# A change to a kernel

A Trainium2 kernel in raw Bass. Each change is traced through the code before it is run; then its result is given, and at the end why.

## The inputs

From the reference program:

~~~python
D_MODEL = 1024
BATCH = 1
SEQ = 1024
DEPTH = 2
N_MIXERS = 4
EPS = 1e-6
D_FF = -(-8 * D_MODEL // (3 * 256)) * 256
GLA_HEADS = 4
GLA_DK = D_MODEL // (2 * GLA_HEADS)
GLA_DV = D_MODEL // GLA_HEADS
GLA_GATE_RANK = 16
GLA_TAU = 16.0
GLA_CHUNK = 64
GLA_IN = 2 * GLA_HEADS * GLA_DK + 2 * GLA_HEADS * GLA_DV + GLA_GATE_RANK
GMLP_D_FFN = 6 * D_MODEL
GMLP_HALF = GMLP_D_FFN // 2
GMLP_GROUPS = 8
GMLP_CHUNK = 128
CONV_WIDTH = 31
NSA_HEADS = 16
NSA_KV_HEADS = 4
NSA_HEAD_DIM = D_MODEL // NSA_HEADS
NSA_CMP_BLOCK = 32
NSA_CMP_STRIDE = 16
NSA_CMP_HIDDEN = 256
NSA_SEL_BLOCK = 64
NSA_TOP_N = 16
NSA_WINDOW = 512
NSA_Q_BLOCK = 128
NSA_IN = NSA_HEADS * NSA_HEAD_DIM + 6 * NSA_KV_HEADS * NSA_HEAD_DIM + 3 * NSA_HEADS
kernel_name = 'hybrid_gla_gmlp_conformer_nsa_trunk'
~~~

The reference program's inputs, by name, type and shape:

~~~text
x: float32 [1, 1024, 1024]
norm_mix: float32 [2, 1024]
norm_ffn: float32 [2, 1024]
norm_final: float32 [1024]
w_ffn_gate: float32 [2, 1024, 2816]
w_ffn_up: float32 [2, 1024, 2816]
w_ffn_down: float32 [2, 2816, 1024]
a_w_in: float32 [1, 1024, 3088]
a_w_gate2: float32 [1, 16, 512]
a_b_gate: float32 [1, 512]
a_g_norm: float32 [1, 256]
a_w_out: float32 [1, 1024, 1024]
b_w_in: float32 [1, 1024, 6144]
b_b_in: float32 [1, 6144]
b_ln_g: float32 [1, 3072]
b_ln_b: float32 [1, 3072]
b_w_s: float32 [1, 8, 128, 128]
b_b_s: float32 [1, 8, 128]
b_w_out: float32 [1, 3072, 1024]
c_w_pw1: float32 [0, 1024, 2048]
c_b_pw1: float32 [0, 2048]
c_w_dw: float32 [0, 31, 1024]
c_b_dw: float32 [0, 1024]
c_ln_g: float32 [0, 1024]
c_ln_b: float32 [0, 1024]
c_w_pw2: float32 [0, 1024, 1024]
c_b_pw2: float32 [0, 1024]
d_w_in: float32 [0, 1024, 2608]
d_pe_k: float32 [0, 32, 64]
d_w_ck1: float32 [0, 2048, 256]
d_w_ck2: float32 [0, 256, 64]
d_pe_v: float32 [0, 32, 64]
d_w_cv1: float32 [0, 2048, 256]
d_w_cv2: float32 [0, 256, 64]
d_w_out: float32 [0, 1024, 1024]
~~~

## The kernel

This version passes the check below. Parts that the changes do not touch are left out, as marked.

~~~python
from contextlib import ExitStack
import numpy as np
import concourse.bass as bass
from concourse import mybir
F32 = mybir.dt.float32
FR = mybir.dt.float32r
U8 = mybir.dt.uint8
ALU = mybir.AluOpType
ACT = mybir.ActivationFunctionType
P = 128
EPS = 1e-6
BANK = 512
# ... lines 13 to 16 left out
class WeightBlocks:
    def __init__(self, phases):
        self.phase, self.slot, self.landed, self.before = {}, [], [], []
        value, last = [0] * STAGES, [0] * STAGES
# ... lines 21 to 29 left out
    def at(self, name, i, b):
        first, per = self.phase[name]
        if isinstance(i, int):
            n = first + per * i + b
            return self.slot[n], self.landed[n], n + 1, self.before[n]
        n = first + per + b
# ... lines 36 to 38 left out
def trunk_kernel(nc, x, norm_mix, norm_ffn, norm_final, w_ffn_gate, w_ffn_up, w_ffn_down,
                 a_w_in, a_w_gate2, a_b_gate, a_g_norm, a_w_out,
                 b_w_in, b_b_in, b_ln_g, b_ln_b, b_w_s, b_b_s, b_w_out,
                 level_masks, causal_matrix, identity, out):
    _, S, D = x.shape
    F = w_ffn_gate.shape[2]
    KT = D // P
    TT = S // P
    HALVES = S // BANK
    H = GLA_HEADS
    DK, DV = D // (2 * H), D // H
    RANK = a_w_gate2.shape[1]
    o_k, o_v, o_g, o_a = H * DK, 2 * H * DK, 2 * H * DK + H * DV, 2 * H * DK + 2 * H * DV
    CH = P
    E = b_w_out.shape[1]
    G = b_w_s.shape[1]
    GC = E // G
    GE = GC // P
    FC = 256
    FT = FC // P
    FSTEPS = F // FC
    assert (KT, TT, HALVES, GE, FT) == (8, 8, 2, 3, 2) and F % FC == 0 and DK == P
# ... lines 61 to 64 left out
    al_d = nc.dram_tensor("a_lr_scratch", (RANK, S), F32).ap()
    u_d = nc.dram_tensor("gmlp_v_scratch", (G, TT, P, GC), F32).ap()
    ring4 = [b % STAGES for b in range(12)]
    blocks = WeightBlocks([
        ("gla", 1, [1] * 64, ring4[:8] * 8),
        ("ffn0", FSTEPS, [2] * 8 + [1] * 4, ring4),
        ("gv", G // 2, [1] * 16, ring4[:8] * 2),
        ("gp", G, [1] * 14, ring4 + [0, 1]),
        ("ffn1", FSTEPS, [2] * 8 + [1] * 4, ring4)])
    with ExitStack() as top:
# ... lines 75 to 80 left out
        ps = top.enter_context(nc.psum_tensor("ps", [P, 8, BANK], F32))
# ... lines 82 to 89 left out
        eps_col = sb("eps_col", [P, 1])
        tick = sb("tick", [P, 1])
        causal = sb("causal", [P, P])
        stats = sb("stats", [P, 5, 3, TT])
        gla = ExitStack()
        def ga(name, shape, dt=F32):
            return make(gla, name, shape, dt)
        early = ExitStack()
        x_in = make(early, "x_in", [P, 2, D])
        xn0 = make(early, "xn0", [P, 2, D])
        x_more = make(early, "x_more", [P, 2, D])
        mask_stage = make(early, "mask_stage", [P, len(LEVELS) + 1, CH])
        al_sb = make(early, "al_sb", [RANK, S])
        wa_stage = make(early, "wa_stage", [P, KT, RANK])
        wa_hi = make(early, "wa_hi", [P, KT, RANK], FR)
        wa_lo = make(early, "wa_lo", [P, KT, RANK], FR)
        evac = make(early, "evac", [P, 4, BANK])
        early.close()
# ... lines 108 to 114 stand in the diff
        zbuf = ga("zbuf", [P, 2, H * CH])
        att = ga("att", [P, H, CH])
        q_dec = ga("q_dec", [P, H, CH])
        k_dec = ga("k_dec", [P, H, CH])
        k_dec_t = ga("k_dec_t", [P, H, CH])
        v_sb = ga("v_sb", [P, D])
        y_hi = ga("y_hi", [P, KT, CH], FR)
        y_lo = ga("y_lo", [P, KT, CH], FR)
        g_sb = ga("g_sb", [P, D])
        soft = ga("soft", [P, H * DK])
# ... lines 125 to 133 stand in the diff
        w_lo_more = ga("w_lo_more", [P, 8 * 2 * BANK - RING], FR)
        gla.close()
        resid = sb("resid", [P, TT, D])
        work = sb("work", [P, 2, D])
        ffn = ExitStack()
        h_hi = make(ffn, "h_hi", [P, FT, S], FR)
        h_lo = make(ffn, "h_lo", [P, FT, S], FR)
        prod = make(ffn, "prod", [P, 2, BANK])
        ffn.close()
        m_hi = sb("m_hi", [P, GE, S], FR)
        m_lo = sb("m_lo", [P, GE, S], FR)
        vn = sb("vn", [P, TT, GC])
# ... lines 146 to 157 left out
        const_ld, wa_ld, wa_hi_done, wa_lo_done, consts_set = (
            sem(n) for n in ("const_ld", "wa_ld", "wa_hi_done", "wa_lo_done", "consts_set"))
# ... lines 160 to 167 left out
        al_ld, xc_ld, qk_ld, v_ld, y_moved = (sem(n) for n in ("al_ld", "xc_ld", "qk_ld", "v_ld", "y_moved"))
        z_ready, g_ready, cum_ready, y_turned, level_ready, k_turned, o_ready, s_ready = (
            sem(n) for n in ("z_ready", "g_ready", "cum_ready", "y_turned", "level_ready", "k_turned",
# ... lines 171 to 196 left out
        def wait(eng, s, value):
            if not isinstance(value, int) or value > 0:
# ... lines 199 to 227 left out
        def src_ffn(layer, i, b):
            if b < 8:
                cols = bass.ds(i * FC, FC)
                return [(0, FC, w_ffn_gate[layer, b * P:(b + 1) * P, cols]),
                        (FC, FC, w_ffn_up[layer, b * P:(b + 1) * P, cols])]
# ... lines 233 to 242 left out
        def src(name, i, b):
            if name == "gla":
# ... lines 245 to 247 left out
            if name == "gp":
                return src_gp(i, b)
            return src_ffn(int(name[-1]), i, b)
        def place(name, b):
            if name == "gla":
# ... lines 253 to 255 left out
            if name == "gp":
                return at_gp(b), (GC if b < 8 else BANK)
            return at_ffn(b), BANK
        def load_block(sp, name, i, b):
            slot, _, _, before = blocks.at(name, i, b)
            wait(sp, w_lo_done, before)
            for col, n, source in src(name, i, b):
                sp.dma_start(stage[:, slot, col:col + n], source).then_inc(staged[slot], 16)
        def gla_used(m):
            if m < 4:
                return proj_ready, 8 * (m + 1)
            return (g_ready, 2 * NC - 5 + m) if m < 6 else (ao_ready, TT * (m - 5))
        def cut_hi(act, name, i, b, used):
            slot, landed, _, _ = blocks.at(name, i, b)
            at, n = place(name, b)
            wait(act, staged[slot], landed)
            if used is not None:
                wait(act, used[0], used[1])
            nc.scalar.activation(w_hi(at, n), stage[:, slot, 0:n], ACT.Copy).then_inc(w_hi_done, 1)
        def cut_lo(pool, name, i, b):
            slot, _, count, _ = blocks.at(name, i, b)
            at, n = place(name, b)
            wait(pool, w_hi_done, count)
            nc.gpsimd.tensor_tensor(w_lo(at, n), stage[:, slot, 0:n], f32(w_hi(at, n)),
                                    ALU.subtract).then_inc(w_lo_done, 1)
# ... lines 281 to 286 left out
        def norm_square(act, n, t, source, slot):
# ... lines 288 to 290 left out
            nc.scalar.activation(stats[:, n, 1, t:t + 1], stats[:, n, 0, t:t + 1], ACT.Sqrt,
                                 bias=eps_col[:, 0:1], scale=1.0 / D).then_inc(rooted[n], 1)
# ... lines 293 to 328 left out
        q_all, k_all = qk_flat[:, 0:H * CH], qk_flat[:, H * CH:2 * H * CH]
        NL = len(LEVELS)
        NC = S // CH
# ... lines 332 to 339 left out
        def _(sp):
# ... lines 341 to 346 left out
            sp.dma_start(ident[:, :], identity).then_inc(const_ld, 16)
            load_block(sp, "gla", 0, 0)
            load_x(2)
            load_block(sp, "gla", 0, 1)
            load_x(3)
            for b in range(2, 6):
                load_block(sp, "gla", 0, b)
            load_x(4)
            load_block(sp, "gla", 0, 6)
            load_block(sp, "gla", 0, 7)
            for t in range(5, TT):
                load_x(t)
            sp.dma_start(wa_stage[:, :, :], a_w_in[0, :, o_a:o_a + RANK].rearrange("(k p) r -> p k r", p=P)
                         ).then_inc(wa_ld, 16)
# ... lines 361 to 372 stand in the diff
                elif which == "qk":
                    sp.dma_start(qk[:, :, :], qk_d[:, :, cols].rearrange("h p t -> p h t")).then_inc(qk_ld, 16)
                else:
                    sp.dma_start(v_sb[:, :], v_d[cols, :]).then_inc(v_ld, 16)
            for m in range(4):
                if m == 2:
                    sp.wait_ge(al_copied, HALVES)
                    sp.dma_start(al_d, al_sb[:, :]).then_inc(al_stored, 16)
                if m == 3:
# ... lines 382 to 387 stand in the diff
                    if j < 4:
                        load_block(sp, "gla", 0, 8 * (m + 1) + 2 * j)
                        load_block(sp, "gla", 0, 8 * (m + 1) + 2 * j + 1)
                    q = 8 * m + j
                    if m % 2 == 0:
                        sp.wait_ge(qk_copied, 8 * (m // 2) + j + 1)
                        dst = qk_d[(m // 2) * H + j % H, :, half(j // H)]
                    else:
                        sp.wait_ge(v_copied, 8 * (m // 2) + j + 1)
                        dst = v_d[tile(j), half(m // 2)]
                    sp.dma_start(dst, evac[:, q % 4, :]).then_inc(evac_stored[q % 4], 16)
                    if q == 25:
# ... lines 400 to 410 stand in the diff
                sp.wait_ge(y_lo_done, of(c, 2, 2))
                cols = bass.ds(col, CH)
                sp.dma_start(f32(x_hi[:, :, cols]), f32(y_hi[:, :, :])).then_inc(y_moved, 16)
                sp.dma_start(f32(x_lo[:, :, cols]), f32(y_lo[:, :, :])).then_inc(y_moved, 16)
            def chunk(c, last):
                before, after = at((c - 1) * CH), at((c + 1) * CH)
                if not isinstance(c, int) or c > 0:
                    move_y(c - 1, before)
                if not last:
                    sp.wait_ge(g_ready, of(c, 2, 2))
                    if not isinstance(c, int) or c < NC - 2:
                        chunk_loads((c + 2) * CH, "al")
                    chunk_loads(after, "xc")
                    sp.wait_ge(qk_decayed, of(c, 2, 2))
                    sp.wait_ge(z_done, of(c, NL, NL))
                    sp.wait_ge(level_ready, of(c, NL + 1, 1))
                    chunk_loads(after, "qk")
                    sp.wait_ge(s_ready, of(c, 2, 2))
# ... lines 429 to 442 stand in the diff
            residual(1)
            sp.wait_ge(qk_decayed, 2 * NC - 1)
# ... lines 445 to 452 stand in the diff
            for b in range(56, 60):
                load_block(sp, "gla", 0, b)
            move_y(NC - 1, (NC - 1) * CH)
            for b in range(60, 64):
                load_block(sp, "gla", 0, b)
            sp.wait_ge(normed[0], TT)
            sp.dma_start(gain_bc[:, :], norm_ffn[0].partition_broadcast(P)).then_inc(gain_ld, 16)
            for b in range(8):
                load_block(sp, "ffn0", 0, b)
            def ffn_loads(layer):
                name = f"ffn{layer}"
                def step(i, last):
                    for b in range(8, 12):
                        load_block(sp, name, i, b)
                    if not last:
                        for b in range(8):
                            load_block(sp, name, i + 1, b)
# ... lines 470 to 473 left out
            for b in range(8):
                load_block(sp, "gv", 0, b)
# ... lines 476 to 479 left out
            def gv(i, last):
                for par in range(2):
                    for j in range(4):
                        if par == 0:
                            load_block(sp, "gv", i, 8 + 2 * j)
                            load_block(sp, "gv", i, 8 + 2 * j + 1)
                        elif not last:
                            load_block(sp, "gv", i + 1, 2 * j)
                            load_block(sp, "gv", i + 1, 2 * j + 1)
                        else:
                            load_block(sp, "gp", 0, 2 * j)
                            load_block(sp, "gp", 0, 2 * j + 1)
# ... lines 492 to 509 left out
            def v_loads(g):
# ... lines 511 to 514 left out
                cols = bass.ds(g * GC, GC)
                sp.dma_start(ln_g_bc[:, :], b_ln_g[0, cols].partition_broadcast(P)).then_inc(ln_ld, 16)
                sp.dma_start(ln_b_bc[:, :], b_ln_b[0, cols].partition_broadcast(P)).then_inc(ln_ld, 16)
# ... lines 518 to 525 left out
            def gp(g, last):
                for b in range(8, 14):
                    load_block(sp, "gp", g, b)
                if not last:
                    sp.wait_ge(sv_ready, of(g, 6, 6))
                    sp.wait_ge(gu_gelu, of(g, 6, 6))
                    sp.wait_ge(sv_biased, of(g, 6, 6))
                    group_loads(g + 1)
                    for b in range(8):
                        load_block(sp, "gp", g + 1, b)
                else:
                    for b in range(8):
                        load_block(sp, "ffn1", 0, b)
            loop(sp, G, gp)
            sp.wait_ge(normed[3], TT)
            sp.dma_start(gain_bc[:, :], norm_final.partition_broadcast(P)).then_inc(gain_ld, 16)
            ffn_loads(1)
            for t in range(TT):
                sp.wait_ge(normed[4], t + 1)
                sp.dma_start(out_d[t], out_slot(t)).then_inc(out_stored[t % 5], 16)
            for s in range(5):
# ... lines 547 to 553 stand in the diff
            pool.wait_ge(wa_hi_done, 1)
            nc.gpsimd.tensor_tensor(wa_lo[:, :, :], wa_stage[:, :, :], f32(wa_hi[:, :, :]),
                                    ALU.subtract).then_inc(wa_lo_done, 1)
            for b in range(8, 40):
                cut_lo(pool, "gla", 0, b)
            def chunk(c, last):
                pool.wait_ge(bcum_done, c + 1)
                for n, b in enumerate(LEVELS):
                    bv, ev = level(bcum[:, :], b), level(ebuf[:, n % 2, :], b)
                    edge = bv[:, :, 0, b - 1:b].to_broadcast([P, H * CH // (2 * b), b])
                    wait(pool, z_done, of(c, NL, max(n - 1, 0)))
# ... lines 565 to 580 stand in the diff
            for b in range(8):
                cut_lo(pool, "ffn0", 0, b)
            def ffn_cuts(layer, after):
                name = f"ffn{layer}"
                def step(i, last):
                    for b in range(8, 12):
                        cut_lo(pool, name, i, b)
                    for b in range(8):
                        if not last:
                            cut_lo(pool, name, i + 1, b)
                        elif after:
                            cut_lo(pool, after, 0, b)
                loop(pool, FSTEPS, step)
            ffn_cuts(0, "gv")
            def gv(i, last):
                for b in range(8, 16):
                    cut_lo(pool, "gv", i, b)
                for b in range(8):
                    if not last:
                        cut_lo(pool, "gv", i + 1, b)
                    else:
                        cut_lo(pool, "gp", 0, b)
# ... lines 603 to 612 left out
            scale_vn(0)
            def gp(g, last):
                for b in range(8, 14):
                    cut_lo(pool, "gp", g, b)
                for b in range(8):
                    if not last:
                        cut_lo(pool, "gp", g + 1, b)
                    else:
                        cut_lo(pool, "ffn1", 0, b)
                if not last:
                    scale_vn(g + 1)
            loop(pool, G, gp)
# ... lines 625 to 631 stand in the diff
                norm_square(act, 0, t, x_slot(t), xn0[:, t % 2, :])
                if t < 4:
                    cut_hi(act, "gla", 0, 2 * t, None)
                    cut_hi(act, "gla", 0, 2 * t + 1, None)
                if t >= 1:
                    norm_hi(act, 0, t - 1)
            norm_hi(act, 0, TT - 1)
            act.wait_ge(wa_ld, 16)
            nc.scalar.activation(wa_hi[:, :, :], wa_stage[:, :, :], ACT.Copy).then_inc(wa_hi_done, 1)
            def exp_abs(c):
                act.wait_ge(z_ready, c + 1)
                wait(act, log_a_done, of(c, 1, 0))
# ... lines 644 to 649 left out
            for m in range(4):
                for j in range(8):
                    if j < 4:
                        cut_hi(act, "gla", 0, 8 * (m + 1) + 2 * j, gla_used(m - 1) if m else None)
                        cut_hi(act, "gla", 0, 8 * (m + 1) + 2 * j + 1, gla_used(m - 1) if m else None)
# ... lines 655 to 659 left out
                    if m == 1 and j == 0:
                        for h in range(HALVES):
                            act.wait_ge(al_ready, h + 1)
                            nc.scalar.activation(al_sb[:, half(h)], ps[0:RANK, 2 * h, :], ACT.Copy
                                                 ).then_inc(al_copied, 1)
            act.wait_ge(al_ld, 16)
# ... lines 666 to 669 left out
                for b in range(2):
                    act.wait_ge(y_turned, of(c, 2, b + 1))
                    nc.scalar.activation(y_hi[:, 4 * b:4 * b + 4, :], k4(ps[:, 6 + b, :]), ACT.Copy
                                         ).then_inc(y_hi_done, 1)
            def cumulated(c):
                act.wait_ge(cum_ready, c + 1)
                wait(act, exponent_done, of(c, NL, 0))
                wait(act, last_exp, of(c, 1, 0))
                nc.scalar.activation(bcum[:, :], ps[:, 3, :], ACT.Copy, scale=1.0 / GLA_TAU).then_inc(bcum_done, 1)
            def chunk(c, last):
                first = isinstance(c, int) and c == 0
# ... lines 681 to 691 stand in the diff
                                     ).then_inc(q_exp, 1)
# ... lines 693 to 704 stand in the diff
                        nc.scalar.activation(k_dec[:, h, :], bcum[:, tile(h)], ACT.Exp, scale=-1.0,
                                             bias=bcum[:, h * CH + CH - 1:h * CH + CH]).then_inc(k_exp, 1)
                    wait(act, state_done, of(c, H, 2))
                    nc.scalar.activation(eb_last[:, :], bcum[:, CH - 1::CH], ACT.Exp).then_inc(last_exp, 1)
                expo(5)
                expo(6)
                if not last:
                    cumulated(c + 1)
                wait(act, y_turned, of(c, 2, 0))
                for b in range(2):
                    act.wait_ge(g_ready, of(c, 2, b + 1))
                    nc.scalar.activation(g_sb[:, half(b)], ps[:, b, :], ACT.Silu).then_inc(g_silu, 1)
                if not last:
                    act.wait_ge(k_turned, c + 1)
# ... lines 719 to 727 stand in the diff
                                         ACT.Square, accum_out=ostat[:, 0, h:h + 1]).then_inc(o_sq, 1)
                    act.wait_ge(o_sq, of(c, H, h + 1))
                nc.scalar.activation(ostat[:, 1, :], ostat[:, 0, :], ACT.Sqrt, bias=eps_col[:, 0:1],
                                     scale=1.0 / DV).then_inc(o_root, 1)
            cumulated(0)
            loop(act, NC, chunk)
            turn_hi(NC - 1)
            for b in range(56, 64):
                cut_hi(act, "gla", 0, b, gla_used(5))
            for t in range(TT + 2):
                if t < TT:
# ... lines 739 to 741 left out
                    if t < 4:
                        cut_hi(act, "ffn0", 0, 2 * t, gla_used(6))
                        cut_hi(act, "ffn0", 0, 2 * t + 1, gla_used(6))
                if t >= 2:
                    norm_hi(act, 1, t - 2)
            def ffn_act(layer, n, after):
                s, name = fsem[layer], f"ffn{layer}"
                before = (go_ready, 16 * G) if layer else gla_used(7)
                def step(i, last):
                    for p in range(4):
# ... lines 752 to 756 left out
                        cut_hi(act, name, i, 8 + p,
                               before if isinstance(i, int) and i == 0 else (s["down_ready"], of(i, 16, 0)))
# ... lines 759 to 761 left out
                    if not last:
                        for b in range(8):
                            cut_hi(act, name, i + 1, b, (s["up_ready"], of(i, 4, 4)))
                        return
                    for t in range(TT + (2 if after else 0)):
                        if t < TT:
                            act.wait_ge(s["down_added"], 16 * i + 2 * t + 2)
                            if after:
                                wait(act, turned[n], 2 * (t - 1))
                                if t < 4:
                                    cut_hi(act, after, 0, 2 * t, (s["up_ready"], of(i, 4, 4)))
                                    cut_hi(act, after, 0, 2 * t + 1, (s["up_ready"], of(i, 4, 4)))
# ... lines 774 to 780 left out
            def gv(i, last):
                for par in range(2):
                    for t in range(TT):
# ... lines 784 to 790 left out
                        if par == 0 and isinstance(i, int) and i == 0:
                            free = (fsem[0]["down_ready"], 16 * FSTEPS)
                        if par == 0:
                            cut_hi(act, "gv", i, 8 + t, free)
                        elif not last:
                            cut_hi(act, "gv", i + 1, t, free)
                        else:
                            cut_hi(act, "gp", 0, t, free)
            loop(act, G // 2, gv)
            act.wait_ge(mv_done, TT)
            nc.scalar.activation(dev[:, :], mv[:, :, 1], ACT.Sqrt, bias=eps_col[:, 0:1]).then_inc(dev_done, 1)
            def gp(g, last):
                outputs_used = (go_ready, of(g, 16, 0)) if not isinstance(g, int) or g else (gv_ready, TT * G)
                act.wait_ge(bu_ld, of(g, 32, 32))
                for q in range(6):
                    hf, e = q // 3, q % 3
                    act.wait_ge(gu_ready, of(g, 6, q + 1))
                    wait(act, m_done, of(g, 6, q - 1))
                    nc.scalar.activation(work[:, 0, half(q % 2)], ps[:, q % 2, :], ACT.Gelu_apprx_tanh,
                                         bias=b_u[:, e:e + 1]).then_inc(gu_gelu, 1)
                    cut_hi(act, "gp", g, 8 + q, outputs_used)
                    act.wait_ge(m_done, of(g, 6, q + 1))
                    nc.scalar.activation(m_hi[:, e, half(hf)], work[:, 1, half(q % 2)], ACT.Copy
                                         ).then_inc(m_hi_done, 1)
                if not last:
                    for b in range(8):
                        cut_hi(act, "gp", g + 1, b, (gu_ready, of(g, 6, 6)))
                    return
                for t in range(TT + 2):
                    if t < TT:
                        act.wait_ge(go_added, 16 * g + 2 * t + 2)
                        wait(act, turned[3], 2 * (t - 1))
                        norm_square(act, 3, t, resid[:, t, :], work[:, t % 2, :])
                        if t < 3:
                            cut_hi(act, "ffn1", 0, 2 * t, (gu_ready, 6 * G))
                            cut_hi(act, "ffn1", 0, 2 * t + 1, (gu_ready, 6 * G))
                    if t == TT:
                        cut_hi(act, "ffn1", 0, 6, (go_ready, 16 * G))
                        cut_hi(act, "ffn1", 0, 7, (go_ready, 16 * G))
                    if t >= 2:
                        norm_hi(act, 3, t - 2)
            loop(act, G, gp)
            ffn_act(1, 4, None)
        @block.vector
        def _(dve):
# ... lines 836 to 840 left out
            dve.wait_ge(const_ld, 16 * 6)
# ... lines 842 to 850 left out
            def scale_q(c):
                dve.wait_ge(qk_ld, of(c, 16, 16))
                nc.vector.tensor_scalar(q_all, q_all, float(DK) ** -0.5, None, ALU.mult).then_inc(q_scaled, 1)
            for m in (1, 3):
                for j in range(8):
# ... lines 856 to 859 left out
                    if m == 3 and j == 4:
                        dve.wait_ge(al_ld, 16)
# ... lines 862 to 870 left out
            def chunk(c, last):
                first = isinstance(c, int) and c == 0
                dve.wait_ge(q_scaled, c + 1)
                def keep(n):
# ... lines 875 to 879 left out
                    nc.vector.tensor_copy(tick[:, :], eps_col[:, :])
                    nc.vector.copy_predicated(att[:, :, :], masks[:, n:n + 1, :].to_broadcast([P, H, CH]),
                                              k4(ps[:, 4 + n % 2, :])).then_inc(level_kept, 1)
                for n, b in enumerate(LEVELS):
# ... lines 884 to 893 left out
                    if n == 2 and not first:
# ... lines 895 to 999 left out
                                            ).then_inc(gv_kept, 1)
            loop(dve, G // 2, gv)
            dve.wait_ge(gv_kept, G)
            for t in range(TT):
                nc.vector.bn_aggr(mv[:, t, :], st_all[:, t, :, :].rearrange("p g s -> p (g s)")).then_inc(mv_done, 1)
            dve.wait_ge(dev_done, 1)
            nc.vector.reciprocal(dev[:, :], dev[:, :]).then_inc(inv_done, 1)
            dve.wait_ge(inv_done, 1)
            def centre(g, t0, n):
                if t0 == 0:
                    dve.wait_ge(vn_ld, of(g, 16 * TT, 16 * TT))
# ... lines 1011 to 1021 stand in the diff
                    t1 = work[:, 1, half(q % 2)]
                    dve.wait_ge(sv_ready, of(g, 6, q + 1))
                    wait(dve, m_hi_done, of(g, 6, q - 1))
                    nc.vector.tensor_tensor(k4(t1), k4(ps[:, 2 + q % 2, :]),
                                            bs_bc[:, :].rearrange("p (o t) -> p o t", o=1).to_broadcast([P, 4, P]),
                                            ALU.add).then_inc(sv_biased, 1)
                    dve.wait_ge(sv_biased, of(g, 6, q + 1))
                    dve.wait_ge(gu_gelu, of(g, 6, q + 1))
                    nc.vector.tensor_tensor(t1, t1, work[:, 0, half(q % 2)], ALU.mult).then_inc(m_done, 1)
                    dve.wait_ge(m_hi_done, of(g, 6, q + 1))
                    nc.vector.tensor_tensor(m_lo[:, e, half(hf)], t1, f32(m_hi[:, e, half(hf)]), ALU.subtract
                                            ).then_inc(m_lo_done, 1)
                def centre_two(t):
                    centre(g + 1, 2 * (t - 4), 2)
                add_down(g, go_ready, go_added, 3 if last else None, True, None if last else centre_two)
            loop(dve, G, gp)
            ffn_dve(1, 4)
        @block.tensor
        def _(pe):
            pe.wait_ge(const_ld, 16)
            for t in range(TT // 2):
                norm_turn(pe, 0, t, xn0[:, t % 2, :])
            pe.wait_ge(x_lo_done[0], TT)
            def gate_logits(c):
# ... lines 1046 to 1053 stand in the diff
                    mm = pe.matmul(ps[:, 3, tile(h)], log_a[:, tile(h)], causal[:, :], start=True, stop=True)
                mm.then_inc(cum_ready, 1)
            for m in range(4):
                if m == 1:
                    pe.wait_ge(wa_lo_done, 1)
                    for h in range(HALVES):
                        for k in range(KT):
                            mm = product(pe, ps[0:RANK, 2 * h, :], wa_hi[:, k, :], wa_lo[:, k, :],
                                         x_hi[:, k, half(h)], x_lo[:, k, half(h)], k, k == KT - 1)
                        mm.then_inc(al_ready, 1)
                for j in range(8):
                    q = 8 * m + j
# ... lines 1066 to 1073 stand in the diff
                    if j < 4 and m:
                        wait(pe, qk_copied if m % 2 else v_copied, 8 * ((m - 1) // 2) + j + 5)
                    elif j >= 4:
                        wait(pe, v_copied if m % 2 else qk_copied, 8 * (m // 2) + j - 3)
                    for k in range(KT):
                        if j == 0:
                            block_cut(pe, "gla", 0, 8 * m + k)
                        at = at_gla(m, k)
                        if m % 2 == 0:
                            col = at + (j % H) * P
                            mm = product(pe, ps[:, 4 + q % 4, :], w_hi(col, P), w_lo(col, P),
                                         x_hi[:, k, half(j // H)], x_lo[:, k, half(j // H)], k, k == KT - 1)
# ... lines 1086 to 1101 left out
            def chunk(c, last):
                first = isinstance(c, int) and c == 0
                def gate(b, k0, k1):
# ... lines 1105 to 1108 left out
                    for k in range(k0, k1):
                        if first:
                            block_cut(pe, "gla", 0, 8 * (4 + b) + k)
# ... lines 1112 to 1116 left out
                def lvl(n):
                    if not first or n >= 2:
# ... lines 1119 to 1135 left out
                if not first:
# ... lines 1137 to 1175 left out
            for q in range(2 * TT):
# ... lines 1177 to 1182 left out
                for k in range(KT):
                    if t == 0:
                        block_cut(pe, "gla", 0, 48 + 8 * ch + k)
# ... lines 1186 to 1193 left out
            def ffn_pe(layer, n_in, n):
                s, name = fsem[layer], f"ffn{layer}"
                def step(i, last):
                    first = isinstance(i, int) and i == 0
                    for p in range(4):
                        hf, j = p // 2, p % 2
                        if first:
                            pe.wait_ge(x_lo_done[n_in], TT + 2 if p == 0 else 2 * TT)
                        wait(pe, s["silu_done"], of(i, 4, p - 1))
                        for which, bank in ((0, p % 2), (1, 2 + p % 2)):
                            if which:
                                wait(pe, s["prod_done"], of(i, 4, p - 1))
                            for k in range(KT):
# ... lines 1207 to 1211 left out
                                if first and p == 0 and which == 0 and k == 3:
                                    norm_turn(pe, n_in, TT - 2, work[:, (TT - 2) % 2, :])
                            mm.then_inc(s["up_ready" if which else "gate_ready"], 1)
                            if first and p == 0 and which == 0:
# ... lines 1216 to 1233 left out
            def gv(i, last):
                first = isinstance(i, int) and i == 0
                for par in range(2):
                    for t in range(TT):
                        if first and par == 0:
                            pe.wait_ge(x_lo_done[2], 2 * t + 2)
                        wait(pe, gv_biased, of(i, 16, 8 * par + t - 3))
                        for k in range(KT):
                            if t == 0:
                                block_cut(pe, "gv", i, 8 * par + k)
                            at = at_gv(8 * par + k)
                            mm = product(pe, ps[:, 4 + t % 4, 0:GC], x_hi[:, k, tile(t)], x_lo[:, k, tile(t)],
                                         w_hi(at, GC), w_lo(at, GC), k, k == KT - 1)
                        mm.then_inc(gv_ready, 1)
                        if first and par == 0 and t < 2:
                            norm_turn(pe, 2, TT - 2 + t, work[:, (TT - 2 + t) % 2, :])
            loop(pe, G // 2, gv)
            def gp(g, last):
# ... lines 1252 to 1257 stand in the diff
                        pe.wait_ge(ws_masked, g + 1)
                    pe.wait_ge(vn_done, of(g, TT, 4 * hf + 4))
                    wait(pe, sv_biased, of(g, 6, q - 1))
                    for c in range(4):
                        mm = pe.matmul(ps[:, 2 + q % 2, tile(c)], vn[:, 4 * hf + c, tile(e)], ws_t[:, :],
                                       start=True, stop=True)
                    mm.then_inc(sv_ready, 1)
                for q in range(6):
                    hf, e = q // 3, q % 3
                    wait(pe, gu_gelu, of(g, 6, q - 1))
                    if q == 1:
                        pe.wait_ge(ws_masked, g + 1)
                    for k in range(KT):
                        if q == 0:
                            block_cut(pe, "gp", g, k)
                        col = at_gp(k) + e * P
# ... lines 1274 to 1282 stand in the diff
                    for ch in range(2):
                        q = 2 * t + ch
                        wait(pe, go_added, of(g, 16, q - 3))
                        for k in range(GE):
                            if t == 0:
                                block_cut(pe, "gp", g, 8 + 2 * k + ch)
                            at = at_gp(8 + 2 * k + ch)
                            mm = product(pe, ps[:, 4 + q % 4, :], m_hi[:, k, tile(t)], m_lo[:, k, tile(t)],
                                         w_hi(at, BANK), w_lo(at, BANK), k, k == GE - 1)
                        mm.then_inc(go_ready, 1)
                    if last and t >= 2:
                        norm_turn(pe, 3, t - 2, work[:, (t - 2) % 2, :])
            loop(pe, G, gp)
            ffn_pe(1, 3, 4)
_INS = ["x", "norm_mix", "norm_ffn", "norm_final", "w_ffn_gate", "w_ffn_up", "w_ffn_down",
        "a_w_in", "a_w_gate2", "a_b_gate", "a_g_norm", "a_w_out",
        "b_w_in", "b_b_in", "b_ln_g", "b_ln_b", "b_w_s", "b_b_s", "b_w_out"]
def _constants():
    s, t = np.arange(P)[:, None], np.arange(P)[None, :]
    levels = [s == t] + [(s // (2 * b) == t // (2 * b)) & (s // b % 2 == 0) & (t // b % 2 == 1) for b in LEVELS]
    return {"level_masks": np.stack(levels, 1).astype(np.float32),
            "causal_matrix": (s <= t).astype(np.float32),
# ... lines 1305 to 1320 left out
~~~

## The check

Each version is built for the chip and then run in the instruction-level simulator with its race detector on. The run must end, and the outputs must be finite and agree with the reference within bounds. A version can fail by a data race, a semaphore race, a deadlock, NaN or inf, wrong values, a read of memory that it has not written, or a refusal by the build. The simulator fills memory that was never written with NaN and refuses most reads of bytes that still belong to an earlier tile.

## Change 1, to the kernel above

~~~diff
--- before.py
+++ after.py
@@ -108,7 +108,7 @@
         xc_hi = ga("xc_hi", [P, KT, CH], FR)
         xc_lo = ga("xc_lo", [P, KT, CH], FR)
         qk = ga("qk", [P, 2 * H, CH])
-        al_c = ga("al_c", [RANK, CH])
+        al_c = ga("al_c", [RANK + 1, CH])
         log_a = ga("log_a", [P, H * DK])
         bcum = ga("bcum", [P, H * CH])
         ebuf = ga("ebuf", [P, 2, H * CH])
@@ -125,9 +125,7 @@
         state = ga("state", [P, H, DV])
         masks = ga("masks", [P, len(LEVELS) + 1, CH], U8)
         gnorm_bc = ga("gnorm_bc", [P, DV])
-        w_gate2 = ga("w_gate2", [RANK, H * DK])
-        b_gate = ga("b_gate", [1, H * DK])
-        ones = ga("ones", [1, P])
+        w_gate2 = ga("w_gate2", [RANK + 1, H * DK])
         eb_last = ga("eb_last", [P, H])
         ostat = ga("ostat", [P, 3, H])
         w_hi_more = ga("w_hi_more", [P, 8 * 2 * BANK - RING], FR)
@@ -361,12 +359,12 @@
             sp.dma_start(mask_stage[:, :, :], level_masks).then_inc(const_ld, 16)
             sp.dma_start(causal[:, :], causal_matrix).then_inc(const_ld, 16)
             sp.dma_start(gnorm_bc[:, :], a_g_norm[0].partition_broadcast(P)).then_inc(const_ld, 16)
-            sp.dma_start(w_gate2[:, :], a_w_gate2[0]).then_inc(const_ld, 16)
-            sp.dma_start(b_gate[:, :], a_b_gate).then_inc(const_ld, 16)
+            sp.dma_start(w_gate2[0:RANK, :], a_w_gate2[0]).then_inc(const_ld, 16)
+            sp.dma_start(w_gate2[RANK:RANK + 1, :], a_b_gate).then_inc(const_ld, 16)
             def chunk_loads(col, which):
                 cols = bass.ds(col, CH)
                 if which == "al":
-                    sp.dma_start(al_c[:, :], al_d[:, cols]).then_inc(al_ld, 16)
+                    sp.dma_start(al_c[0:RANK, :], al_d[:, cols]).then_inc(al_ld, 16)
                 elif which == "xc":
                     sp.dma_start(f32(xc_hi[:, :, :]), f32(x_hi[:, :, cols])).then_inc(xc_ld, 16)
                     sp.dma_start(f32(xc_lo[:, :, :]), f32(x_lo[:, :, cols])).then_inc(xc_ld, 16)
@@ -382,6 +380,7 @@
                     sp.wait_ge(turned[0], 2 * TT)
                     sp.wait_ge(x_lo_done[0], 2 * TT)
                     sp.wait_ge(al_stored, 16)
+                    sp.dma_start(al_c[RANK:RANK + 1, :], causal_matrix[0:1, :]).then_inc(const_ld, 16)
                     chunk_loads(0, "al")
                     chunk_loads(0, "xc")
                 for j in range(8):
@@ -400,11 +399,15 @@
                         for s in range(4):
                             sp.wait_ge(evac_stored[s], 16 * 6)
                         chunk_loads(0, "qk")
+            for b in range(40, 44):
+                load_block(sp, "gla", 0, b)
             for s in range(4):
                 sp.wait_ge(evac_stored[s], 16 * 8)
             chunk_loads(0, "v")
-            for b in range(8):
-                load_block(sp, "gla", 0, 40 + b)
+            sp.wait_ge(z_ready, 1)
+            chunk_loads(CH, "al")
+            for b in range(44, 48):
+                load_block(sp, "gla", 0, b)
             def at(value):
                 return value if isinstance(value, int) else sp.snap(value)
             def move_y(c, col):
@@ -429,14 +432,14 @@
                     chunk_loads(after, "v")
             def residual(t):
                 sp.dma_start(resid[:, t, :], x_d[t]).then_inc(xr_ld[t // 3 > 0], 16)
-            sp.wait_ge(z_ready, 1)
-            chunk_loads(CH, "al")
             chunk(0, False)
             with sp.Fori(1, NC - 2) as c:
                 chunk(c, False)
             chunk(NC - 2, False)
+            for b in range(48, 52):
+                load_block(sp, "gla", 0, b)
             chunk(NC - 1, True)
-            for b in range(48, 52):
+            for b in range(52, 56):
                 load_block(sp, "gla", 0, b)
             sp.wait_ge(g_ready, 2 * NC)
             residual(0)
@@ -445,8 +448,6 @@
             sp.wait_ge(z_done, NL * NC)
             sp.wait_ge(level_ready, (NL + 1) * (NC - 1) + 1)
             residual(2)
-            for b in range(52, 56):
-                load_block(sp, "gla", 0, b)
             sp.wait_ge(o_ready, 2 * NC)
             for t in range(3, TT):
                 residual(t)
@@ -547,7 +548,6 @@
                 sp.wait_ge(out_stored[s], 16 * ((TT - 1 - s) // 5 + 1))
         @block.gpsimd
         def _(pool):
-            nc.gpsimd.memset(ones[:, :], 1.0).then_inc(consts_set, 1)
             nc.gpsimd.memset(eps_col[:, :], EPS).then_inc(consts_set, 1)
             for b in range(8):
                 cut_lo(pool, "gla", 0, b)
@@ -565,16 +565,16 @@
                     nc.gpsimd.tensor_tensor(ev[:, :, 1, :], bv[:, :, 1, :], edge, ALU.subtract)
                     nc.gpsimd.tensor_tensor(ev[:, :, 0, :], edge, bv[:, :, 0, :],
                                             ALU.subtract).then_inc(exponent_done, 1)
-                    if n == 1 and isinstance(c, int) and c == 0:
-                        for b5 in range(40, 48):
-                            cut_lo(pool, "gla", 0, b5)
+                    if 1 <= n <= 4 and isinstance(c, int) and (c == 0 or last):
+                        for b8 in (2 * n - 2, 2 * n - 1):
+                            cut_lo(pool, "gla", 0, (48 if last else 40) + b8)
                 pool.wait_ge(g_silu, of(c, 2, 2))
                 gv_ = g_sb[:, :].rearrange("p (h e) -> p h e", h=H)
                 for h in range(H):
                     gain = nc.gpsimd.tensor_tensor(gv_[:, h, :], gv_[:, h, :], gnorm_bc[:, :], ALU.mult)
                 gain.then_inc(g_gained, 1)
                 if last:
-                    for b in range(48, 64):
+                    for b in range(56, 64):
                         cut_lo(pool, "gla", 0, b)
             pool.wait_ge(const_ld, 16 * 6)
             loop(pool, NC, chunk)
@@ -625,7 +625,8 @@
             ffn_cuts(1, None)
         @block.scalar
         def _(act):
-            act.wait_ge(consts_set, 2)
+            act.wait_ge(consts_set, 1)
+            nc.scalar.activation(tick[:, :], eps_col[:, :], ACT.Sqrt)
             for t in range(TT):
                 act.wait_ge(x_ld[t % 4], 16 * (t // 4 + 1))
                 wait(act, turned[0], 2 * (t - 1))
@@ -681,11 +682,15 @@
                 def expo(n):
                     act.wait_ge(exponent_done, of(c, NL, n + 1))
                     nc.scalar.activation(ebuf[:, n % 2, :], ebuf[:, n % 2, :], ACT.Exp).then_inc(exp_done, 1)
+                def panel_part(n):
+                    for b in (2 * n - 2, 2 * n - 1):
+                        if first:
+                            cut_hi(act, "gla", 0, 40 + b, gla_used(3))
+                        elif last:
+                            cut_hi(act, "gla", 0, 48 + b, gla_used(4))
                 expo(0)
                 expo(1)
-                if first:
-                    for b in range(8):
-                        cut_hi(act, "gla", 0, 40 + b, gla_used(3))
+                panel_part(1)
                 act.wait_ge(bcum_done, c + 1)
                 wait(act, o_ready, of(c, 2, 0))
                 nc.scalar.activation(q_dec[:, :, :], bcum[:, :].rearrange("p (h t) -> p h t", h=H), ACT.Exp
@@ -693,12 +698,15 @@
                 if not last:
                     exp_abs(c + 1)
                 expo(2)
+                panel_part(2)
                 if not first:
                     turn_hi(c - 1)
                 expo(3)
+                panel_part(3)
                 if not last:
                     softplus(c + 1)
                 expo(4)
+                panel_part(4)
                 if not last:
                     wait(act, k_turned, of(c, 1, 0))
                     for h in range(H):
@@ -719,9 +727,6 @@
                     wait(act, s_ready, of(c, 2, 0))
                     nc.scalar.activation(k_dec_t[:, :, :], k4(ps[:, 2, :]), ACT.Copy).then_inc(k_dec_t_done, 1)
                     act.wait_ge(log_a_done, c + 2)
-                else:
-                    for b in range(48, 56):
-                        cut_hi(act, "gla", 0, b, gla_used(4))
                 for h in range(H):
                     act.wait_ge(o_ready, of(c, 2, h // 2 + 1))
                     nc.scalar.activation(soft[:, 0:DV], ps[:, 6 + h // 2, (h % 2) * DV:(h % 2 + 1) * DV],
@@ -1011,11 +1016,15 @@
                 for t in range(t0, t0 + n):
                     nc.vector.tensor_scalar(vn[:, t, :], vn[:, t, :], mv[:, t, 0:1], dev[:, t:t + 1], ALU.subtract,
                                             ALU.mult).then_inc(vn_centred, 1)
-            centre(0, 0, TT)
-            def gp(g, last):
+            def mask_spatial(g):
                 dve.wait_ge(ws_turned, g + 1)
                 wait(dve, sv_ready, of(g, 6, 0))
                 nc.vector.tensor_tensor(ws_t[:, :], ps[:, 1, 0:P], causal[:, :], ALU.mult).then_inc(ws_masked, 1)
+            mask_spatial(0)
+            centre(0, 0, TT)
+            def gp(g, last):
+                if not isinstance(g, int) or g:
+                    mask_spatial(g)
                 dve.wait_ge(bu_ld, of(g, 32, 32))
                 for q in range(6):
                     hf, e = q // 3, q % 3
@@ -1046,8 +1055,7 @@
                 pe.wait_ge(al_ld, of(c, 16, 16))
                 if not isinstance(c, int) or c > 0:
                     pe.wait_ge(state_done, of(c, H, 2 - H))
-                pe.matmul(ps[:, 2, :], al_c[:, :], w_gate2[:, :], start=True, stop=False)
-                pe.matmul(ps[:, 2, :], ones[:, :], b_gate[:, :], start=False, stop=True).then_inc(z_ready, 1)
+                pe.matmul(ps[:, 2, :], al_c[:, :], w_gate2[:, :], start=True, stop=True).then_inc(z_ready, 1)
             def cumulate(c):
                 pe.wait_ge(log_a_done, c + 1)
                 for h in range(H):
@@ -1066,8 +1074,7 @@
                     if q == 4:
                         pe.wait_ge(x_lo_done[0], 2 * TT)
                     if q == 28:
-                        pe.wait_ge(const_ld, 16 * 6)
-                        pe.wait_ge(consts_set, 2)
+                        pe.wait_ge(const_ld, 16 * 7)
                         gate_logits(0)
                     if q == 31:
                         cumulate(0)
@@ -1252,6 +1259,7 @@
                 pe.wait_ge(ws_ld, of(g, 16, 16))
                 wait(pe, gu_gelu, of(g, 6, 0))
                 pe.transpose(ps[:, 1, 0:P], ws_raw[:, :], ident[:, :]).then_inc(ws_turned, 1)
+                lag = 2 if isinstance(g, int) and g == 0 else 1
                 def spatial(q):
                     hf, e = q // 3, q % 3
                     if q == 0:
@@ -1274,9 +1282,10 @@
                         mm = product(pe, ps[:, q % 2, :], w_hi(col, P), w_lo(col, P), x_hi[:, k, half(hf)],
                                      x_lo[:, k, half(hf)], k, k == KT - 1)
                     mm.then_inc(gu_ready, 1)
-                    if q >= 1:
-                        spatial(q - 1)
-                spatial(5)
+                    if q >= lag:
+                        spatial(q - lag)
+                for q in range(6 - lag, 6):
+                    spatial(q)
                 for t in range(TT):
                     if t % 4 == 0:
                         pe.wait_ge(m_lo_done, of(g, 6, 3 + 3 * (t // 4)))
~~~

### Trace

1. Hunks in order.
   - `al_c` and `w_gate2` grow to 17 rows; `b_gate` and `ones` go.
   - `a_b_gate` loads into `w_gate2` row 16, and `al_c` loads cover rows 0:16.
   - A seventh `const_ld` DMA fills `al_c` row 16 from `causal_matrix[0:1, :]`.
   - SP moves blocks 40..55 and the first "al" load.
   - Pool drops the `ones` memset and splits its cuts two per level, n = 1..4.
   - ACT waits `consts_set` 1, writes `tick`, and spreads its cuts in `panel_part`.
   - DVE calls `mask_spatial(0)` before `centre(0, 0, TT)`.
   - PE uses one K=17 matmul, waits `const_ld` 112, and uses `lag` 2 in group 0.

2. Values of the folded bias. `causal_matrix` is `s <= t`, so row 0 is 128 ones. Row 16 of `al_c` times row 16 of `w_gate2` adds the bias to every token, as the old ones matmul did. Shapes are lhsT [17,128], rhs [17,512], output one 2 KiB bank; both operands start at partition 0. `start=True, stop=True` on the only matmul is a complete group. The later "al" loads write rows 0:16 only, so row 16 survives all eight chunks.

3. Who orders row 16 before its first read? PE at q == 28 does `pe.wait_ge(const_ld, 16 * 7)`: ident, masks, causal, gnorm, two `w_gate2` pieces and the new one make 7. SP issues it on reaching m == 3 and needs nothing from q = 28, so no cycle.

4. Can the seventh DMA's partial increments satisfy a wait for 96 early? The DMA page warns of two DMAs in flight on one semaphore. Pool's wait for 96 stands after its cuts to block 39, so it is still pending when the seventh is issued. DVE's `dve.wait_ge(const_ld, 16 * 6)` stands before `for m in (1, 3)`, the loop of its v evacuations. SP at m = 1 waits `v_copied` 1..8 before reaching m = 3. With only six issued, 96 means all six landed, so the value is at least 96 before the seventh starts. PE's first wait for 16 lies ahead of the turns that SP waits on through `turned[0]`. No wait is confused.

5. Aliasing of `al_c`. Offsets from the overlay base: `xc_hi`, `xc_lo` and `qk` take 12288 bytes, so `al_c` is 12288..12800, inside `xn0` (8192..16384). The new DMA follows `turned[0]` 2*TT and `x_lo_done[0]` 2*TT, so readers of `xn0` on partition 16 are done. At the other end, `resid[:, 3, :]` starts at 12288 and is loaded after `o_ready` 2*NC, which PE signals past the last gate logits.

6. Removing `b_gate` and `ones` frees 2048 + 512 bytes, moving `w_hi_more` down. Taking seven levels, `w_gate2` ends at 59904 and `w_hi_more` starts near 59968, unpadded; it was near 62528. `ffn` runs 40960..61440, with `prod` at 57344..61440. So `prod` now overlaps `w_hi_more`, a new alias. Who separates them? The `prod` producer acts on gate/up results, which PE issues after every output-projection matmul. The Trainium skill (TensorE page) says matmuls complete in program order, and those matmuls had waited on the cuts. The new alias is ordered. The early buffers end at 42496, well below.

7. `consts_set`: one memset remains, and the two printed waits are now 1 and gone. Lines 836 to 840 are left out, so a DVE wait there cannot be seen. ACT's new Sqrt reads `eps_col` after that wait and writes `tick`. DVE writes `tick` only in `chunk`, behind many ACT increments such as `rooted`; ACT is strict FIFO, so the two writes are ordered.

8. Chunk 0 cuts. SP loads 40..43, then v, waits `z_ready` 1, loads "al" for chunk 1, then 44..47. Taking four stage slots, 44 and 45 need `w_lo_done` 41 and 42, from Pool's n = 1; 46 and 47 need 43 and 44, from n = 2. Before `expo(2)`, ACT runs `exp_abs(1)`, waiting `z_ready` 2; its "al" load precedes 44, so SP's stall does not starve it. Pool n = 4 waits `z_done` 3, whose third z plausibly needs level 0 released by PE. Would PE demand blocks 46 and 47 before that level? PE's order in 1119 to 1175 is left out, so that stays open without printed evidence of a cycle.

9. Last chunk. SP loads 48..51 before `chunk(NC - 1, True)`. Its `move_y(NC-2)` needs `turn_hi`, which ACT reaches after `panel_part(2)`, consuming 48..51 exactly. Blocks 52..55 load after, for parts 3 and 4, and need cuts 48..51 only. No cycle between SP and ACT. ACT and Pool counts run 48..55, then 56..63, each once.

10. `panel_part(1)` in the last chunk waits `g_ready` 2*8-5+4 = 15, PE's first gate half of chunk 7, before `expo(2)`. If PE placed that half behind level 2, this would hang. The deciding PE lines are left out; the operands `xc` and blocks 32..39 are long present, and nothing printed puts that half behind level 2.

11. `mask_spatial(0)` first: PE's transpose waits `ws_ld` and `gu_gelu` 0, neither fed by `centre`. No cycle. `gp` skips it for integer 0 and runs it for later g, so `ws_masked` counts once per group. Bank 1: PE at q == 1 still waits `ws_masked` before overwriting it.

12. Lag 2 by hand. gu(0) and gu(1) go without gelu. gu(2) waits `gu_gelu` 1, which ACT gives before blocking on `m_done` 1; spatial(0) follows and gives `sv_ready` 1, hence `m_done` 1. gu(3) waits `gu_gelu` 2: gelu(1) needs `m_done` 1, present. spatial(1) follows. gu(4) needs gelu(2), which needs `m_done` 2 from spatial(1). gu(5) needs gelu(3) and spatial(2), issued after gu(4). The tail issues spatial(4), spatial(5). Banks 0/1 are reused only after the matching gelu; banks 2/3 wait on `sv_biased` q-1. A lag of 2 is exactly the slack available.

13. Weighing: no printed line yields a fault. The main exposure is a hang through `g_ready` 15 or the chunk 0 panel pace against unseen PE order. The riskiest new access is PE's read of `al_c` row 16, closed by `pe.wait_ge(const_ld, 16 * 7)`. The forecast is a pass.

Verdict before the run: it passes the check (chance of passing: 76 in 100).

### Result

The version passed the check.

## Why change 1 passed

A near version deadlocked:

~~~text
DeadlockException: Deadlock detected!
simulate(): machine quiescent with 17 timeline(s) still parked — deadlock:
  core 0 I-1614: parked on SemWait { wait: SyncWait { sync_type: semaphore, id: 104, ant_name: Some("w_hi_done"), wait_mode: sem_ge_imm, wait_value: Some(43), wait_reg: None }, receive_overhead_ns: 35 }
  core 0 I-244: parked on SemWait { wait: SyncWait { sync_type: semaphore, id: 105, ant_name: Some("w_lo_done"), wait_mode: sem_ge_imm, wait_value: Some(43), wait_reg: None }, receive_overhead_ns: 0 }
[cut]
~~~

From that version to this one:

~~~diff
--- before.py
+++ after.py
@@ -405,4 +405,6 @@
                 sp.wait_ge(evac_stored[s], 16 * 8)
             chunk_loads(0, "v")
+            sp.wait_ge(z_ready, 1)
+            chunk_loads(CH, "al")
             for b in range(44, 48):
                 load_block(sp, "gla", 0, b)
@@ -431,6 +433,4 @@
             def residual(t):
                 sp.dma_start(resid[:, t, :], x_d[t]).then_inc(xr_ld[t // 3 > 0], 16)
-            sp.wait_ge(z_ready, 1)
-            chunk_loads(CH, "al")
             chunk(0, False)
             with sp.Fori(1, NC - 2) as c:
~~~

The riskiest point is chunk 0, where ACT's cuts of blocks 40..47 are now spread over four `panel_part` calls with `exp_abs(1)` between parts 1 and 2. `exp_abs(1)` waits `z_ready` 2. PE gives that only after `al_ld` reaches 32, so SP must already have issued the "al" load for chunk 1. Here SP does `sp.wait_ge(z_ready, 1)` and `chunk_loads(CH, "al")` before `load_block` for 44..47, so its later stall on stage slots cannot hold that load back.

The near version put both lines after blocks 44..47. Blocks 44 and 45 need `w_lo_done` 41 and 42, which part 1 supplies. Block 46 needs 43, the value in the message. Pool can give 43 only once it passes `w_hi_done` 43, also in the message, and that comes from `panel_part(2)`. ACT stands before it in `exp_abs(1)`, likely on `z_ready` 2, since the message is cut and names no semaphore there. That wait needs the "al" load queued behind block 46, which closes the cycle.

The rule comes from the code: each queue runs in program order, so a load that a later cut depends on must not stand behind a load needing that cut.

On a chip. No chip run of this version is shown, and a pass in the simulator leaves that open.

The trace in hindsight. Step 8 decided it: "its "al" load precedes 44, so SP's stall does not starve it." Its slot counts, 41 and 42 then 43 and 44, agree with the message. Step 1 misnames the moved load: `chunk_loads(CH, "al")` is the second "al" load, for chunk 1, as step 8 says. Steps 8 and 10 left PE's order open because those lines are left out. The passing run shows that neither the pace of blocks 46 and 47 nor the wait for `g_ready` 15 hangs in the simulator. Step 7's doubt about an unseen DVE wait on `consts_set` also came to nothing. Step 12's count holds: with lag 2, gu(2) needs only `gu_gelu` 1, while a lag of 3 would put spatial(0) behind gu(3), which needs `gu_gelu` 2 and hence `m_done` 1 (not run).

To carry over. When buffered weight cuts are spread among other waits on one engine, list every wait now standing between two cuts, and check that the loading queue issues what those waits need before any load that stalls on a slot the later cuts free.
